# A change to a kernel

A Trainium2 kernel in Tile. Each change is traced through the code before it is run; then its result is given, and at the end why.

## The inputs

From the reference program:

~~~python
D_MODEL = 2048
BATCH = 1
SEQ = 256
DEPTH = 1
GLA_HEADS = 4
GLA_KEY_DIM = D_MODEL // 2
GLA_VAL_DIM = D_MODEL
GLA_HEAD_K = GLA_KEY_DIM // GLA_HEADS
GLA_HEAD_V = GLA_VAL_DIM // GLA_HEADS
GK_RANK = 16
GATE_LOGIT_NORMALIZER = 16.0
GLA_CHUNK = 64
DIFF_HEAD_DIM = 64
DIFF_HEADS = D_MODEL // (2 * DIFF_HEAD_DIM)
DIFF_QK_DIM = DIFF_HEADS * 2 * DIFF_HEAD_DIM
DIFF_VAL_DIM = DIFF_HEADS * 2 * DIFF_HEAD_DIM
Q_BLOCK = 128
SPLIT_SIZES = (
    GLA_KEY_DIM,
    GLA_KEY_DIM,
    GLA_VAL_DIM,
    GLA_VAL_DIM,
    GK_RANK,
    DIFF_QK_DIM,
    DIFF_QK_DIM,
    DIFF_VAL_DIM,
    DIFF_VAL_DIM,
    D_MODEL,
    D_MODEL,
)
N_IN = 4 * GLA_KEY_DIM // 2 + 2 * GLA_VAL_DIM + GK_RANK + 2 * DIFF_QK_DIM + 2 * DIFF_VAL_DIM + 2 * D_MODEL
EPS = 1e-6
kernel_name = "gla_diffattn_gated_hybrid"
_drawn_inputs = setup_inputs
def setup_inputs(seed: int = 0) -> dict:
    key = jax.random.key(seed)
    ks = jax.random.split(key, 13)
    f32 = jnp.float32
    x = jax.random.normal(ks[0], (BATCH, SEQ, D_MODEL), f32)
    pre_norm_g = 1.0 + 0.02 * jax.random.normal(ks[1], (DEPTH, D_MODEL), f32)
    post_norm_g = 1.0 + 0.02 * jax.random.normal(ks[2], (DEPTH, D_MODEL), f32)
    w_in = jax.random.normal(ks[3], (DEPTH, D_MODEL, N_IN), f32) * D_MODEL ** -0.5
    gla_gk_w2 = jax.random.normal(ks[4], (DEPTH, GK_RANK, GLA_KEY_DIM), f32) * GK_RANK ** -0.5
    gla_gk_b = 0.1 * jax.random.normal(ks[5], (DEPTH, GLA_KEY_DIM), f32)
    gla_norm_g = 1.0 + 0.02 * jax.random.normal(ks[6], (DEPTH, GLA_HEAD_V), f32)
    diff_lambda = 0.1 * jax.random.normal(ks[7], (DEPTH, 4, DIFF_HEAD_DIM), f32)
    diff_norm_g = 1.0 + 0.02 * jax.random.normal(ks[8], (DEPTH, 2 * DIFF_HEAD_DIM), f32)
    w_branch_a = jax.random.normal(ks[9], (DEPTH, GLA_VAL_DIM, D_MODEL), f32) * GLA_VAL_DIM ** -0.5
    w_branch_b = jax.random.normal(ks[10], (DEPTH, DIFF_VAL_DIM, D_MODEL), f32) * DIFF_VAL_DIM ** -0.5
    w_out = jax.random.normal(ks[11], (DEPTH, D_MODEL, D_MODEL), f32) * D_MODEL ** -0.5
    return {"x": x, "pre_norm_g": pre_norm_g, "post_norm_g": post_norm_g, "w_in": w_in,
            "gla_gk_w2": gla_gk_w2, "gla_gk_b": gla_gk_b, "gla_norm_g": gla_norm_g,
            "diff_lambda": diff_lambda, "diff_norm_g": diff_norm_g,
            "w_branch_a": w_branch_a, "w_branch_b": w_branch_b, "w_out": w_out}
def setup_inputs(seed=0):
    import zlib
    import numpy as np
    out = dict(_drawn_inputs(seed))
    spreads = {}
    factors = {}
    for name, (base, spread) in spreads.items():
        noise = np.random.default_rng([zlib.crc32(name.encode()), seed]).standard_normal(out[name].shape)
        drawn = base * np.exp(spread * noise) if base else spread * noise
        out[name] = __import__('jax').numpy.asarray(drawn.astype(out[name].dtype))
    for name, factor in factors.items():
        out[name] = (out[name] * factor).astype(out[name].dtype)
    return out
~~~

## The kernel

This version passes the check below.

~~~python
from contextlib import ExitStack
import concourse.bass as bass
from concourse import mybir
from concourse._compat import with_exitstack
F32 = mybir.dt.float32
F32R = mybir.dt.float32r
BF16 = mybir.dt.bfloat16
U8 = mybir.dt.uint8
AF = mybir.ActivationFunctionType
ALU = mybir.AluOpType
AX = mybir.AxisListType
P = 128
D = 2048
S = 256
KT = D // P
EPS = 1e-6
LAM_INIT = 0.2
LEVELS = (1, 2, 4, 8, 16, 32, 64)
VG = (416, 416, 416, 416, 400)
RANK = 16
AHEAD = 4
WARM = 8
def chunk_plan():
    plan = []
    at = 0
    for g, n in enumerate(VG):
        lr = RANK if g == 0 else 0
        plan.append((f"v{g}", "tok", "w_in", ([(6144, RANK)] if lr else []) + [(2048 + at, n - lr if lr else n)]))
        at += n - lr
    for hf in range(2):
        for name, base in (("k", 1024), ("q", 0)):
            for c in range(4):
                plan.append((f"{name}{hf}{c}", "chan", "w_in", [(base + 512 * hf + P * c, P)]))
    for g in range(4):
        plan.append((f"ag{g}", "tok", "w_in", [(4096 + 512 * g, 512)]))
    o = 6144 + RANK
    def heads(g):
        plan.append((f"dv{g}", "tok", "w_in", [(o + 4096 + 512 * g, 512)]))
        plan.append((f"bg{g}", "tok", "w_in", [(o + 6144 + 512 * g, 512)]))
        for pair in range(2):
            for n, name in enumerate(("dq", "dk")):
                for c in (2 * pair, 2 * pair + 1):
                    plan.append((f"{name}{g}{c}", "chan", "w_in", [(o + 2048 * n + 512 * g + P * c, P)]))
    def gate(br, f):
        plan.append((f"m{br}{f}", "chan", "w_in", [(o + 8192 + 2048 * br + P * f, P)]))
    def branch(br, f):
        plan.append((f"y{br}{f}", "chan", ("w_branch_a", "w_branch_b")[br], [(P * f, P)]))
    heads(0)
    heads(1)
    for f in range(KT):
        gate(0, f)
        branch(0, f)
    heads(2)
    heads(3)
    for f in range(KT):
        gate(1, f)
    for f in range(KT):
        branch(1, f)
    for g in range(4):
        plan.append((f"o{g}", "tok", "w_out", [(512 * g, 512)]))
    return plan
@with_exitstack
def hybrid_kernel(ctx: ExitStack, tc, xt, xn, preg, postg, w, w2, gkb, glag, lamv, diffg, ident_d, causal_d, lmask_d, out):
    nc = tc.nc
    pe, act, dve, pool, sp = nc.tensor, nc.scalar, nc.vector, nc.gpsimd, nc.sync
    const = ctx.enter_context(tc.tile_pool(name="const", bufs=1))
    wpool = ctx.enter_context(tc.tile_pool(name="wpool", bufs=3))
    big = ctx.enter_context(tc.tile_pool(name="big", bufs=32))
    small = ctx.enter_context(tc.tile_pool(name="small", bufs=2))
    psum = ctx.enter_context(tc.tile_pool(name="psum", bufs=4, space=bass.MemoryType.PSUM))
    count = [0]
    def u(shape, name, dtype=F32):
        count[0] += 1
        return big.tile(shape, dtype, tag="u", name=f"{name}_{count[0]}")
    def sm(shape, name, dtype=F32, bufs=2):
        count[0] += 1
        return small.tile(shape, dtype, tag=name, name=f"{name}_{count[0]}", bufs=bufs)
    def t2(shape, name):
        count[0] += 1
        return small.tile(shape, F32, tag="t2", name=f"{name}_{count[0]}", bufs=8)
    def ps(tag):
        count[0] += 1
        return psum.tile([P, 512], F32, tag=tag, name=f"{tag}_{count[0]}")
    def f32(ap):
        return ap.bitcast(F32)
    plan = chunk_plan()
    halves = []
    off = 0
    for key, kind, _, cols in plan:
        n = sum(c for _, c in cols)
        size = (4 if kind == "tok" else KT) * n
        for _ in range(KT // 4 if kind == "tok" else 1):
            halves += [(key, off, size, 0), (key, off, size, 1)]
            off += size * P
    ready = {}
    emitted = [0]
    raws = {}
    def emit_half():
        j = emitted[0]
        emitted[0] += 1
        key, at, size, h = halves[j]
        if h == 0:
            raws[at] = wpool.tile([P, 2048], F32, tag="raw", name=f"raw_{at}")
        raw = raws[at]
        src = w[at : at + P * size].rearrange("(p n) -> p n", p=P)
        n = size // 2
        fine = 2 if j == 0 else 1
        if h == 0:
            if j < 8:
                load_x(j)
            for a, b in ((0, n // 2), (n // 2, n), (n, size)) if j == 0 else ((0, n), (n, size)) if j < 8 else ((0, size),):
                sp.dma_start(raw[:, a:b], src[:, a:b])
            if j < 8:
                load_x(j + 1)
        if j < 8:
            prep_x(2 * j)
            if j:
                prep_x(2 * j + 1)
                square_x(j)
        if key == "o3" and j + 1 < len(halves):
            hi_t, lo_t = u([P, 1024], "keep", F32R), u([P, 1024], "keep", F32R)
        else:
            hi_t = wpool.tile([P, 1024], F32R, tag="hi", name=f"hi_{j}")
            lo_t = wpool.tile([P, 1024], F32R, tag="lo", name=f"lo_{j}")
        for i in range(fine):
            a, b = n * i // fine, n * (i + 1) // fine
            r = raw[:, n * h + a : n * h + b]
            act.activation(hi_t[:, a:b], r, AF.Copy)
            dve.tensor_tensor(out=lo_t[:, a:b], in0=r, in1=f32(hi_t[:, a:b]), op=ALU.subtract)
            if j == 0 and i == 0:
                prep_x(1)
                square_x(0)
        ready[j] = (key, hi_t, lo_t)
    used = [0]
    def take(key):
        j = used[0]
        used[0] += 1
        while emitted[0] < min(j + 1 + AHEAD, len(halves)):
            emit_half()
        name, hi, lo = ready.pop(j)
        assert name == key, (name, key)
        return hi, lo
    xh = [u([P, 4, S], "xh", F32R) for _ in range(4)]
    xl = [u([P, 4, S], "xl", F32R) for _ in range(4)]
    preg_s = const.tile([P, KT], F32, name="preg_s")
    pool.dma_start(preg_s, preg)
    act.preload_act_table_set("natural_log_exp_and_others")
    xraw = [u([P, 4, S], "xraw") for _ in range(4)]
    def load_x(i):
        sp.dma_start(xraw[i // 2][:, 2 * (i % 2) : 2 * (i % 2) + 2, :], xt[:, 2 * i : 2 * i + 2, :])
    def prep_x(kt):
        i, j = kt // 4, kt % 4
        src = xraw[i][:, j, :]
        g = preg_s[:, kt : kt + 1]
        hi = xh[i][:, j, :]
        act.activation(hi, src, AF.Copy, scale=g)
        dve.scalar_tensor_tensor(out=xl[i][:, j, :], in0=src, scalar=g, in1=f32(hi), op0=ALU.mult, op1=ALU.subtract)
    ssum = t2([P, 512], "ssum")
    def square_x(i):
        src = xraw[i // 2][:, 2 * (i % 2) : 2 * (i % 2) + 2, :].rearrange("p a t -> p (a t)")
        t = t2([P, 512], "xsq") if i else ssum
        act.activation(t, src, AF.Square)
        if i:
            pool.tensor_tensor(out=ssum, in0=ssum, in1=t, op=ALU.add)
    ident = const.tile([P, P], F32, name="ident")
    causal = const.tile([P, 3, P], F32, name="causal")
    lmask = const.tile([P, len(LEVELS) + 2, S], U8, name="lmask")
    w2_raw = u([P, 1024], "w2_raw")
    w2_s = u([P, 1024], "w2_s", F32R)
    pool.memset(w2_raw, 0.0)
    gkb_s = const.tile([P, 8], F32, name="gkb_s")
    glag_s = const.tile([P, 4], F32, name="glag_s")
    diffg_s = const.tile([P, 1], F32, name="diffg_s")
    lam_s = sm([P, 4, 64], "lam_s", bufs=1)
    def load_constants():
        for i in range(4):
            sp.dma_start(w2_raw[32 * i : 32 * i + RANK, :], w2)
        sp.dma_start(ident, ident_d)
        for t, src in ((gkb_s, gkb), (glag_s, glag), (diffg_s, diffg), (causal, causal_d)):
            sp.dma_start(t, src)
        sp.dma_start(lam_s, lamv.partition_broadcast(P))
        yield
        for n in range(0, len(LEVELS) + 2, 4):
            m = min(4, len(LEVELS) + 2 - n)
            t = u([P, 4, S], "lmask")
            sp.dma_start(t[:, :m, :], lmask_d[:, n : n + m, :])
            pool.tensor_copy(lmask[:, n : n + m, :], t[:, :m, :])
            yield
    ones = const.tile([P, P], F32, name="ones")
    dve.memset(ones, 1.0)
    warm = ps("bg")
    for _ in range(WARM):
        pe.matmul(warm[:, :P], ones, ones, start=True, stop=True)
    rstd = const.tile([P, 2], F32, name="rstd")
    half_rstd = const.tile([P, 2], F32, name="half_rstd")
    rstd_bc = const.tile([P, S], F32, name="rstd_bc")
    neg_lam = const.tile([P, 1], F32, name="neg_lam")
    neg_half = const.tile([P, 8], F32, name="neg_half")
    pool.memset(neg_half, -0.5)
    def rsqrt(dst, src):
        pool.tensor_tensor(out=dst, in0=src, in1=neg_half[:, : src.free_size()], op=ALU.pow)
    def norm():
        bank = ps("bg")
        for b in range(2):
            for i in range(2):
                c = S * i + P * b
                pe.matmul(bank[:, 2 * b : 2 * b + 2], ssum[:, c : c + P], ones[:, :2], start=i == 0, stop=i == 1)
        tot = sm([P, 2], "ssq2", bufs=1)
        dve.tensor_scalar(out=tot, in0=bank[:, :4].rearrange("p (b i) -> p b i", b=2)[:, :, 0], scalar1=1.0 / D, scalar2=EPS, op0=ALU.mult, op1=ALU.add)
        rsqrt(rstd, tot)
        dve.tensor_scalar(out=half_rstd, in0=rstd, scalar1=0.5, scalar2=None, op0=ALU.mult)
    def norm_row():
        bank = ps("bg")
        for b in range(2):
            diag = sm([P, P], "diag")
            dve.tensor_scalar(out=diag, in0=ident, scalar1=rstd[:, b : b + 1], scalar2=None, op0=ALU.mult)
            pe.matmul(bank[:, P * b : P * b + P], ones, diag, start=True, stop=True)
        dve.tensor_copy(rstd_bc, bank[:, :S])
    def lam():
        prod = sm([P, 2, 64], "lamp", bufs=1)
        for i in range(2):
            dve.tensor_tensor(out=prod[:, i, :], in0=lam_s[:, 2 * i, :], in1=lam_s[:, 2 * i + 1, :], op=ALU.mult)
        dots = sm([P, 2], "lamd", bufs=1)
        dve.tensor_reduce(out=dots, in_=prod, op=ALU.add, axis=AX.X)
        act.activation(dots, dots, AF.Exp)
        dve.tensor_scalar(out=neg_lam, in0=dots[:, 1:2], scalar1=dots[:, 0:1], scalar2=-LAM_INIT, op0=ALU.subtract, op1=ALU.add)
        dve.tensor_scalar(out=diffg_s, in0=diffg_s, scalar1=1.0 - LAM_INIT, scalar2=None, op0=ALU.mult)
    def x_ops(kt):
        return xh[kt // 4][:, kt % 4, :], xl[kt // 4][:, kt % 4, :]
    tasks = []
    DONE = object()
    latest = [None]
    def pump(n=1):
        with tc.issue_after(latest[0]):
            for task in tasks[:n]:
                if next(task, DONE) is DONE:
                    tasks.remove(task)
    def product(out, pairs, first, last):
        for n, (lhs, rhs) in enumerate(pairs):
            i = pe.matmul(out, lhs, rhs, start=first and n == 0, stop=last and n == len(pairs) - 1)
        return i.ins
    def token_major(key, n, ops, step=1):
        banks = [ps("mm"), ps("mm")]
        for q in range(8):
            hi, lo = take(key)
            for j in range(2):
                kt = 2 * q + j
                wh, wl = hi[:, n * j : n * j + n], lo[:, n * j : n * j + n]
                ah, al = ops(kt)
                for b in range(2):
                    t = slice(P * b, P * b + P)
                    latest[0] = product(banks[b][:, :n], ((ah[:, t], wh), (ah[:, t], wl), (al[:, t], wh)), kt == 0, kt == KT - 1)
            if q % 2:
                pump(step)
        return banks
    def channel_major(key, ops):
        o = ps("mm")[:, :S]
        for h in range(2):
            hi, lo = take(key)
            for j in range(8):
                kt = 8 * h + j
                wh, wl = hi[:, P * j : P * j + P], lo[:, P * j : P * j + P]
                ah, al = ops(kt)
                latest[0] = product(o, ((wh, ah), (wh, al), (wl, ah)), kt == 0, kt == KT - 1)
        return o
    def gate(bank, b, dst):
        t = t2([P, 512], "tanh")
        act.activation(t, bank, AF.Tanh, scale=half_rstd[:, b : b + 1])
        dve.scalar_tensor_tensor(out=dst, in0=t, scalar=1.0, in1=bank, op0=ALU.add, op1=ALU.mult)
    def split_out(bank, hi, lo, gain):
        act.activation(hi, bank, AF.Copy, scale=gain)
        dve.scalar_tensor_tensor(out=lo, in0=bank, scalar=gain, in1=f32(hi), op0=ALU.mult, op1=ALU.subtract)
    vh = [u([P, 2, 512], "vh", F32R) for _ in range(4)]
    vl = [u([P, 2, 512], "vl", F32R) for _ in range(4)]
    lr = const.tile([P, 2, P], F32, name="lr")
    pool.memset(lr, 0.0)
    gp = [u([P, 2, 4, P], "gp") for _ in range(2)]
    def forget_gate():
        bank = ps("bg")
        for b in range(2):
            pe.transpose(bank[:, P * b : P * b + P], lr[:, b, :], ident)
        top = t2([P, 512], "lrh").bitcast(F32R)
        lrt = sm([P, S], "lrt", F32R, bufs=1)
        act.activation(top[:, :S], bank[:, :S], AF.Copy)
        for i in (0, 64):
            act.activation(lrt[i : i + 32, :], bank[i : i + 32, :S], AF.Copy)
            r = slice(i + 32, i + 64)
            dve.tensor_tensor(out=lrt[r, :], in0=bank[r, :S], in1=f32(top[r, :S]), op=ALU.subtract)
        top = u([P, 1024], "w2h", F32R)
        r = slice(64, P)
        act.activation(w2_s[:64, :], w2_raw[:64, :], AF.Copy)
        act.activation(top[r, :], w2_raw[r, :], AF.Copy)
        dve.tensor_tensor(out=w2_s[r, :], in0=w2_raw[r, :], in1=f32(top[r, :]), op=ALU.subtract)
        yield
        for hf in range(2):
            for c in range(2):
                bank = ps("bg")
                for i in range(2):
                    ct = 4 * hf + 2 * c + i
                    o = bank[:, S * i : S * i + S]
                    pe.matmul(o, w2_s[:, P * ct : P * ct + P], lrt, start=True, stop=True)
                for i in range(2):
                    ct = 4 * hf + 2 * c + i
                    act.activation(gp[hf][:, :, 2 * c + i, :], bank[:, S * i : S * i + S].rearrange("p (b t) -> p b t", b=2), AF.Identity, bias=gkb_s[:, ct : ct + 1])
            yield
        e = [u([P, 1024], "e") for _ in range(2)]
        z = [t.rearrange("p b c t -> p (b c t)") for t in gp]
        for hf in range(2):
            act.activation(e[hf], z[hf], AF.Abs)
            yield
            act.activation(e[hf], e[hf], AF.Exp, scale=-1.0)
            yield
        for hf in range(2):
            act.activation(e[hf], e[hf], AF.Ln, bias=1.0)
        for hf in range(2):
            yield
            dve.scalar_tensor_tensor(out=z[hf], in0=z[hf], scalar=0.0, in1=e[hf], op0=ALU.min, op1=ALU.subtract)
    def evacuate(start, banks, n, lo):
        c0 = start
        while lo < n:
            h, c = c0 // 512, c0 % 512
            m = min(n - lo, 512 - c)
            for b in range(2):
                src, r = banks[b][:, lo : lo + m], rstd[:, b : b + 1]
                hi = vh[h][:, b, c : c + m]
                act.activation(hi, src, AF.Copy, scale=r)
                dve.scalar_tensor_tensor(out=vl[h][:, b, c : c + m], in0=src, scalar=r, in1=f32(hi), op0=ALU.mult, op1=ALU.subtract)
            lo += m
            c0 += m
    start = 0
    for g, n in enumerate(VG):
        if g == 1:
            tasks.append(load_constants())
        banks = token_major(f"v{g}", n, x_ops)
        if g == 0:
            norm()
            for b in range(2):
                for i in range(4):
                    act.activation(lr[:, b, 32 * i : 32 * i + RANK], banks[b][:, :RANK], AF.Copy, scale=rstd[:, b : b + 1])
            evacuate(0, banks, n, RANK)
            start = n - RANK
        else:
            evacuate(start, banks, n, 0)
            start += n
            if g == 2:
                with tc.issue_after(latest[0]):
                    norm_row()
                lam()
                tasks.append(forget_gate())
    att = [None, None]
    def view(t, off, *dims):
        base = t[:, 0:1] if len(t.shape) == 2 else t.rearrange("p a b c -> p (a b c)")[:, 0:1]
        return bass.AP(base.tensor, base.offset + off, [list(base.ap[0])] + [list(d) for d in dims])
    def gla_scores(hf, q, k):
        pre = gp[hf]
        suf = u([P, 2, 4, P], "suf")
        pool.memset(suf, 0.0)
        aall = u([P, 3, 2, P], "att")
        a = aall[:, :2]
        pool.memset(a, 0.0)
        bank = ps("bg")
        for b in range(2):
            for h in range(2):
                o = bank[:, P * (2 * b + h) : P * (2 * b + h) + P]
                for i in range(2):
                    pe.matmul(o, k[:, b, 2 * h + i, :], q[:, b, 2 * h + i, :], start=i == 0, stop=i == 1)
        dve.copy_predicated(a.rearrange("p b h t -> p (b h t)"), lmask[:, 7:9, :].rearrange("p a t -> p (a t)"), bank)
        yield
        for n, m in enumerate(LEVELS):
            segs = 256 // m
            late = ((512 - m, 2), (2 * m, segs), (1, m))
            early = ((512 + m, 2), (2 * m, segs), (1, m))
            xq = t2([P, 512], "xq")
            xk = t2([P, 512], "xk")
            xqv = xq.rearrange("p (b s m) -> p b s m", b=2, m=m)
            xkv = view(xk, 0, (m, 2), (2 * m, segs), (1, m))
            act.activation(xqv, view(pre, m, *late), AF.Exp, scale=1.0 / 16.0)
            dve.tensor_tensor(out=xqv, in0=xqv, in1=view(q, m, *late), op=ALU.mult)
            if m == 1:
                pool.tensor_copy(xkv, view(k, 0, *early))
            else:
                act.activation(xkv, view(suf, 0, *early), AF.Exp, scale=1.0 / 16.0)
                dve.tensor_tensor(out=xkv, in0=xkv, in1=view(k, 0, *early), op=ALU.mult)
            dve.tensor_tensor(out=view(suf, 0, *early), in0=view(suf, 0, *early), in1=view(pre, 2 * m - 1, (513 - 2 * m, 2), (2 * m, segs), (0, m)), op=ALU.add)
            dve.tensor_tensor(out=view(pre, m, *late), in0=view(pre, m, *late), in1=view(pre, m - 1, (513, 2), (2 * m, segs), (0, m)), op=ALU.add)
            yield
            bank = ps("bg")
            for h in range(2):
                o = bank[:, :S].rearrange("p (b h t) -> p b h t", b=2, h=2)[:, :, h, :]
                for i in range(2):
                    c = 2 * h + i
                    pe.matmul(o, xk[:, P * c : P * c + P], xq.rearrange("p (b c t) -> p b c t", b=2, c=4)[:, :, c, :], start=i == 0, stop=i == 1)
            dims = ((256 - m, 2), (2 * m, P // m), (1, m))
            dve.copy_predicated(view(aall, m, *dims), lmask[:, n, :].rearrange("p (b s m) -> p b s m", b=2, m=m), bank[:, :S].rearrange("p (b s m) -> p b s m", b=2, m=m))
            yield
        xq = t2([P, 512], "xq")
        xk = t2([P, 512], "xk")
        flat = "p c t -> p (c t)"
        act.activation(xq, pre[:, 1].rearrange(flat), AF.Exp, scale=1.0 / 16.0)
        dve.tensor_tensor(out=xq, in0=xq, in1=q[:, 1].rearrange(flat), op=ALU.mult)
        act.activation(xk, suf[:, 0].rearrange(flat), AF.Exp, scale=1.0 / 16.0)
        dve.tensor_tensor(out=xk, in0=xk, in1=k[:, 0].rearrange(flat), op=ALU.mult)
        yield
        bank = ps("bg")
        for h in range(2):
            for i in range(2):
                c = slice(P * (2 * h + i), P * (2 * h + i) + P)
                pe.matmul(bank[:, P * h : P * h + P], xk[:, c], xq[:, c], start=i == 0, stop=i == 1)
        act.activation(aall[:, 2].rearrange(flat), bank[:, :S], AF.Copy)
        ah, al = u([P, 3, 2, P], "ath", F32R), u([P, 3, 2, P], "atl", F32R)
        att[hf] = ah, al
        act.activation(ah, aall, AF.Copy)
        dve.tensor_tensor(out=al, in0=aall, in1=f32(ah), op=ALU.subtract)
        yield
    for hf in range(2):
        ts = {}
        for name in ("k", "q"):
            ts[name] = u([P, 2, 4, P], name)
            for c in range(4):
                o = channel_major(f"{name}{hf}{c}", x_ops).rearrange("p (b t) -> p b t", b=2)
                bc = rstd_bc.rearrange("p (b t) -> p b t", b=2)
                if name == "k":
                    dve.tensor_tensor(out=ts[name][:, :, c, :], in0=o, in1=bc, op=ALU.mult)
                else:
                    dve.scalar_tensor_tensor(out=ts[name][:, :, c, :], in0=o, scalar=1.0 / 16.0, in1=bc, op0=ALU.mult, op1=ALU.mult)
                pump(1)
        tasks.append(gla_scores(hf, ts["q"], ts["k"]))
    oah = [u([P, 2, 2, S], "oah", F32R) for _ in range(4)]
    oal = [u([P, 2, 2, S], "oal", F32R) for _ in range(4)]
    def gla_out(hf, gates):
        og = []
        for h in range(2):
            (ah, al), xh_, xl_ = att[hf], vh[2 * hf + h], vl[2 * hf + h]
            banks = [ps("bg"), ps("bg")]
            trio = lambda i, b: ((ah[:, i, h, :], xh_[:, b, :]), (ah[:, i, h, :], xl_[:, b, :]), (al[:, i, h, :], xh_[:, b, :]))
            product(banks[0], trio(0, 0), True, True)
            product(banks[1], trio(2, 0), True, False)
            product(banks[1], trio(1, 1), False, True)
            ssq = sm([P, 2], "gssq")
            junk = sm([P, 512], "junk", BF16, bufs=1)
            for b in range(2):
                act.activation(junk, banks[b], AF.Square, accum_out=ssq[:, b : b + 1])
            dve.tensor_scalar(out=ssq, in0=ssq, scalar1=1.0 / 512.0, scalar2=EPS, op0=ALU.mult, op1=ALU.add)
            rsqrt(ssq, ssq)
            dve.tensor_tensor(out=ssq, in0=ssq, in1=half_rstd, op=ALU.mult)
            o = gates[h]
            for b in range(2):
                dve.scalar_tensor_tensor(out=o[:, b, :], in0=banks[b], scalar=ssq[:, b : b + 1], in1=o[:, b, :], op0=ALU.mult, op1=ALU.mult)
            og.append(o)
            yield
        for j in range(4):
            bank = ps("bg")
            for h in range(2):
                for b in range(2):
                    pe.transpose(bank[:, P * (2 * h + b) : P * (2 * h + b) + P], og[h][:, b, P * j : P * j + P], ident)
            i = 2 * hf + j // 2
            hi = oah[i][:, j % 2].rearrange("p h t -> p (h t)")
            lo = oal[i][:, j % 2].rearrange("p h t -> p (h t)")
            split_out(bank, hi, lo, glag_s[:, j : j + 1])
            if j % 2:
                yield
    gates = []
    for g in range(4):
        banks = token_major(f"ag{g}", 512, x_ops)
        t = u([P, 2, 512], "ua")
        for b in range(2):
            gate(banks[b], b, t[:, b, :])
        gates.append(t)
        if g % 2:
            tasks.append(gla_out(g // 2, gates[g - 1 :]))
    obh, obl = [], []
    def diff_split(tq, tk):
        q2, kh, kl = u([P, 2, 2, S], "q2", F32R), u([P, 2, 2, S], "kh", F32R), u([P, 2, S], "kl", F32R)
        for m in range(2):
            own, other = slice(64 * m, 64 * m + 64), slice(64 - 64 * m, P - 64 * m)
            act.activation(q2[own, m], tq[own], AF.Copy)
            dve.tensor_tensor(out=q2[other, m], in0=tq[own], in1=f32(q2[own, m]), op=ALU.subtract)
            act.activation(kh[own, m], tk[own], AF.Copy)
            act.activation(kh[other, m], tk[own], AF.Copy)
            dve.tensor_tensor(out=kl[own], in0=tk[own], in1=f32(kh[own, m]), op=ALU.subtract)
        return q2, kh, kl
    def diff_pair(g, pair, tq, tk, vv, uu):
        oh, ol = obh[g], obl[g]
        q2, kh, kl = diff_split(tq, tk)
        cm = causal.rearrange("p a t -> p (a t)")
        cuts = ((0, P), (P, 3 * P))
        yield
        yield
        for h in (2 * pair, 2 * pair + 1):
            i2 = h % 2
            prob = [t2([P, 384], f"prob{m}") for m in range(2)]
            mx = sm([P, 4], "mx", bufs=3)
            z = sm([P, 4], "z", bufs=3)
            banks = [ps("bg"), ps("bg")]
            for b in range(2):
                lo, up = cuts[b]
                t, n = slice(P * b, P * b + P), up - lo
                for m in range(2):
                    pe.matmul(banks[m][:, lo:up], q2[:, m, i2, t], kh[:, m, i2, :n], start=True, stop=False)
                for m in range(2):
                    r = slice(64 * m, 64 * m + 64)
                    pe.matmul(banks[m][:, lo:up], q2[r, m, i2, t], kl[r, i2, :n], start=False, stop=True)
            for m in range(2):
                for b in range(2):
                    lo, up = cuts[b]
                    dve.tensor_tensor_reduce(out=prob[m][:, lo:up], in0=banks[m][:, lo:up], in1=cm[:, lo:up], scale=1.0, scalar=-3e38, op0=ALU.add, op1=ALU.max, accum_out=mx[:, 2 * m + b : 2 * m + b + 1])
            dve.tensor_scalar(out=mx, in0=mx, scalar1=-0.125, scalar2=None, op0=ALU.mult)
            for m in range(2):
                for b in range(2):
                    lo, up = cuts[b]
                    i = 2 * m + b
                    act.activation(prob[m][:, lo:up], prob[m][:, lo:up], AF.Exp, scale=0.125, bias=mx[:, i : i + 1], accum_out=z[:, i : i + 1])
            yield
            c = sm([P, 2], "c", bufs=2)
            dve.reciprocal(out=c, in_=z[:, 2:4])
            dve.scalar_tensor_tensor(out=c, in0=z[:, 0:2], scalar=neg_lam, in1=c, op0=ALU.mult, op1=ALU.mult)
            for b in range(2):
                lo, up = cuts[b]
                dve.scalar_tensor_tensor(out=prob[0][:, lo:up], in0=prob[1][:, lo:up], scalar=c[:, b : b + 1], in1=prob[0][:, lo:up], op0=ALU.mult, op1=ALU.add)
            yield
            bank = ps("bg")
            for i in range(3):
                pe.transpose(bank[:, P * i : P * i + P], prob[0][:, P * i : P * i + P], ident)
            wt = t2([P, 384], "wt")
            act.activation(wt, bank[:, :384], AF.Copy)
            yield
            if h % 2 == 0:
                og = t2([P, 2, 2, P], "ogb")
            bank = ps("bg")
            hv = slice(P * h, P * h + P)
            pe.matmul(bank[:, :P], wt[:, :P], vv[:, 0, hv], start=True, stop=True)
            pe.matmul(bank[:, P : 2 * P], wt[:, P : 2 * P], vv[:, 0, hv], start=True, stop=False)
            pe.matmul(bank[:, P : 2 * P], wt[:, 2 * P :], vv[:, 1, hv], start=False, stop=True)
            ssq = sm([P, 2], "dssq", bufs=2)
            junk = sm([P, P], "junkd", BF16, bufs=1)
            for b in range(2):
                act.activation(junk, bank[:, P * b : P * b + P], AF.Square, accum_out=ssq[:, b : b + 1])
            e = sm([P, 2], "de", bufs=2)
            dve.scalar_tensor_tensor(out=e, in0=z[:, 0:2], scalar=EPS, in1=z[:, 0:2], op0=ALU.mult, op1=ALU.mult)
            dve.scalar_tensor_tensor(out=e, in0=ssq, scalar=1.0 / 128.0, in1=e, op0=ALU.mult, op1=ALU.add)
            rsqrt(e, e)
            dve.tensor_tensor(out=e, in0=e, in1=half_rstd, op=ALU.mult)
            for b in range(2):
                dve.scalar_tensor_tensor(out=og[:, h % 2, b, :], in0=bank[:, P * b : P * b + P], scalar=e[:, b : b + 1], in1=uu[:, b, hv], op0=ALU.mult, op1=ALU.mult)
            yield
        bank = ps("bg")
        for i in range(2):
            for b in range(2):
                pe.transpose(bank[:, P * (2 * i + b) : P * (2 * i + b) + P], og[:, i, b, :], ident)
        hi = oh[:, 2 * pair : 2 * pair + 2, :].rearrange("p h t -> p (h t)")
        lo = ol[:, 2 * pair : 2 * pair + 2, :].rearrange("p h t -> p (h t)")
        split_out(bank, hi, lo, diffg_s)
        yield
    def diff_heads(g):
        banks = token_major(f"dv{g}", 512, x_ops)
        vv = u([P, 2, 512], "dv")
        for b in range(2):
            act.activation(vv[:, b, :], banks[b], AF.Copy, scale=rstd[:, b : b + 1])
        banks = token_major(f"bg{g}", 512, x_ops)
        uu = u([P, 2, 512], "ub")
        for b in range(2):
            gate(banks[b], b, uu[:, b, :])
        obh.append(u([P, 4, S], "obh", F32R))
        obl.append(u([P, 4, S], "obl", F32R))
        for pair in range(2):
            ts = []
            for name in ("dq", "dk"):
                t = t2([P, 2, S], name)
                for c in range(2):
                    o = channel_major(f"{name}{g}{2 * pair + c}", x_ops)
                    dve.tensor_tensor(out=t[:, c, :], in0=o, in1=rstd_bc, op=ALU.mult)
                    pump(1)
                ts.append(t)
            tasks.append(diff_pair(g, pair, ts[0], ts[1], vv, uu))
    def a_ops(kt):
        h, j = kt // 4, kt % 4
        i = 2 * (h // 2) + j // 2
        return oah[i][:, j % 2, h % 2, :], oal[i][:, j % 2, h % 2, :]
    def b_ops(kt):
        return obh[kt // 4][:, kt % 4, :], obl[kt // 4][:, kt % 4, :]
    def merge_gate(br, f, dst):
        o = channel_major(f"m{br}{f}", x_ops)
        dve.tensor_tensor(out=dst, in0=o, in1=rstd_bc, op=ALU.mult)
        act.activation(dst, dst, AF.Tanh, scale=0.5)
    diff_heads(0)
    diff_heads(1)
    part = [u([P, 4, S], "part") for _ in range(4)]
    for f in range(KT):
        t = sm([P, S], "mgate", bufs=3)
        merge_gate(0, f, t)
        pump(1)
        o = channel_major(f"y0{f}", a_ops)
        dve.scalar_tensor_tensor(out=part[f // 4][:, f % 4, :], in0=t, scalar=1.0, in1=o, op0=ALU.add, op1=ALU.mult)
        pump(1)
    diff_heads(2)
    diff_heads(3)
    gb = [u([P, 4, S], "gateb") for _ in range(4)]
    for f in range(KT):
        merge_gate(1, f, gb[f // 4][:, f % 4, :])
        pump(2)
    while tasks:
        pump()
    mh = [u([P, 4, S], "mh", F32R) for _ in range(4)]
    ml = [u([P, 4, S], "ml", F32R) for _ in range(4)]
    for f in range(KT):
        o = channel_major(f"y1{f}", b_ops)
        i, j = f // 4, f % 4
        t = gb[i][:, j, :]
        dve.scalar_tensor_tensor(out=t, in0=t, scalar=1.0, in1=o, op0=ALU.add, op1=ALU.mult)
        dve.tensor_tensor(out=t, in0=t, in1=part[i][:, j, :], op=ALU.add)
        hi = mh[i][:, j, :]
        act.activation(hi, t, AF.Copy, scale=0.5)
        dve.scalar_tensor_tensor(out=ml[i][:, j, :], in0=t, scalar=0.5, in1=f32(hi), op0=ALU.mult, op1=ALU.subtract)
    pg = [u([P, 1024], "pg") for _ in range(2)]
    for i in range(2):
        sp.dma_start(pg[i], postg[1024 * i : 1024 * i + 1024].partition_broadcast(P))
    xres = []
    for b in range(2):
        xres.append([])
        for i in range(2):
            t = u([P, 1024], "xres")
            sp.dma_start(t, xn[P * b : P * b + P, 1024 * i : 1024 * i + 1024])
            xres[b].append(t)
    yg = [[u([P, 1024], "yg") for _ in range(2)] for _ in range(2)]
    ssq = sm([P, 2, 5], "ossq", bufs=1)
    def m_ops(kt):
        return mh[kt // 4][:, kt % 4, :], ml[kt // 4][:, kt % 4, :]
    def square(b, bank, n, i):
        junk = sm([P, 512], "junk", BF16, bufs=1)
        act.activation(junk[:, :n], bank, AF.Square, accum_out=ssq[:, b, i : i + 1])
    def gain(b, bank, lo, n):
        c = slice(lo % 1024, lo % 1024 + n)
        dve.tensor_tensor(out=yg[b][lo // 1024][:, c], in0=bank, in1=pg[lo // 1024][:, c], op=ALU.mult)
    def subtotal(b, parts):
        r = sm([P, 1], "or", bufs=2)
        dve.tensor_reduce(out=r, in_=ssq[:, b, :parts], op=ALU.add, axis=AX.X)
        dve.tensor_scalar(out=r, in0=r, scalar1=1.0 / D, scalar2=EPS, op0=ALU.mult, op1=ALU.add)
        return r
    def last_part(b, bank, lo, n, i, r):
        square(b, bank, n, i)
        dve.scalar_tensor_tensor(out=r, in0=ssq[:, b, i : i + 1], scalar=1.0 / D, in1=r, op0=ALU.mult, op1=ALU.add)
        rsqrt(r, r)
        gain(b, bank, lo, n)
        for lo, up, mixed, queue in ((0, 512, False, sp), (512, 1024, False, act), (1024, 1536, False, sp), (1536, 2048, False, act)):
            c = slice(lo % 1024, lo % 1024 + up - lo)
            t, x = yg[b][lo // 1024][:, c], xres[b][lo // 1024][:, c]
            if mixed:
                act.activation(t, t, AF.Copy, scale=r)
                pool.tensor_tensor(out=t, in0=t, in1=x, op=ALU.add)
            else:
                dve.scalar_tensor_tensor(out=t, in0=t, scalar=r, in1=x, op0=ALU.mult, op1=ALU.add)
            queue.dma_start(out[P * b : P * b + P, lo:up], t)
    for g in range(3):
        banks = token_major(f"o{g}", 512, m_ops)
        for b in range(2):
            square(b, banks[b], 512, g)
            gain(b, banks[b], 512 * g, 512)
    bank = ps("mm")
    kept = []
    for q in range(8):
        kept.append(take("o3"))
        for j in range(2):
            wh, wl = (t[:, 512 * j : 512 * j + 512] for t in kept[q])
            ah, al = (t[:, :P] for t in m_ops(2 * q + j))
            product(bank, ((ah, wh), (ah, wl), (al, wh)), q + j == 0, q == 7 and j == 1)
    last_part(0, bank, 1536, 512, 3, subtotal(0, 3))
    for c in range(2):
        bank = ps("mm")
        for kt in range(KT):
            lo = 512 * (kt % 2) + 256 * c
            wh, wl = (t[:, lo : lo + 256] for t in kept[kt // 2])
            ah, al = (t[:, P:] for t in m_ops(kt))
            product(bank[:, :256], ((ah, wh), (ah, wl), (al, wh)), kt == 0, kt == KT - 1)
        if c == 0:
            square(1, bank[:, :256], 256, 3)
            gain(1, bank[:, :256], 1536, 256)
            r = subtotal(1, 4)
        else:
            last_part(1, bank[:, :256], 1792, 256, 4, r)
def kernel(**inputs):
    import numpy as np
    import concourse.bacc as bacc
    import concourse.tile as tile
    from concourse.bass_utils import run_bass_kernel_spmd
    a = {n: np.asarray(x) for n, x in inputs.items()}
    f = np.float32
    flip = lambda t: np.concatenate([t[:P], t[P:][::-1]], axis=0)
    x = flip(a["x"][0])
    mats = {n: a[n][0] for n in ("w_in", "w_branch_a", "w_branch_b", "w_out")}
    pieces = []
    for _, kind, src, cols in chunk_plan():
        m = np.concatenate([mats[src][:, c : c + n] for c, n in cols], axis=1) if len(cols) > 1 else mats[src][:, cols[0][0] : cols[0][0] + cols[0][1]]
        n = m.shape[1]
        t = m.reshape(KT, P, n).transpose(1, 0, 2)
        for q in range(4) if kind == "tok" else (None,):
            s = t if q is None else t[:, 4 * q : 4 * q + 4]
            pieces.append(np.ascontiguousarray(s).reshape(-1))
    w = np.concatenate(pieces)
    i = np.arange(P)
    low = i[None, :] <= i[:, None]
    causal = np.stack([np.where(low, 0.0, -1e30), np.zeros((P, P)), np.where(low.T, 0.0, -1e30)], axis=1).astype(f)
    lmask = np.zeros((P, len(LEVELS) + 2, S), f)
    for n, m in enumerate(LEVELS):
        for b in range(2):
            for c, t in enumerate(t for t in range(P) if (t // m) % 2 == 1 - b):
                ok = i // m == t // m + (1 if b else -1)
                for h in range(2):
                    lmask[:, n, 128 * b + 64 * h + c] = ok
    eye = np.eye(P, dtype=f)
    for r in range(2):
        lmask[:, len(LEVELS) + r] = np.concatenate([eye, eye], axis=1)
    arrays = {
        "xt": np.ascontiguousarray(x.T.reshape(KT, P, S).transpose(1, 0, 2)),
        "xn": np.ascontiguousarray(x),
        "preg": np.ascontiguousarray(a["pre_norm_g"][0].reshape(KT, P).T),
        "postg": np.ascontiguousarray(a["post_norm_g"][0]),
        "w": w,
        "w2": np.ascontiguousarray(a["gla_gk_w2"][0]),
        "gkb": np.ascontiguousarray(a["gla_gk_b"][0].reshape(8, P).T),
        "glag": np.ascontiguousarray(a["gla_norm_g"][0].reshape(4, P).T),
        "lamv": np.ascontiguousarray(a["diff_lambda"][0]),
        "diffg": np.ascontiguousarray(a["diff_norm_g"][0].reshape(P, 1)),
        "ident": np.eye(P, dtype=f),
        "causal": causal,
        "lmask": lmask,
    }
    nc = bacc.Bacc("TRN2", target_bir_lowering=False, num_devices=1)
    args = [nc.dram_tensor(f"in_{n}_dram", v.shape, mybir.dt.from_np(v.dtype), kind="ExternalInput").ap() for n, v in arrays.items()]
    args.append(nc.dram_tensor("out_0_dram", (S, D), F32, kind="ExternalOutput").ap())
    with tile.TileContext(nc) as tc:
        hybrid_kernel(tc, *args)
    r = run_bass_kernel_spmd(nc, [{f"in_{n}_dram": v for n, v in arrays.items()}], core_ids=[0])
    return flip(r.results[0]["out_0_dram"]).reshape(1, S, D)
~~~

## The check

Each version is built for the chip and then run in the instruction-level simulator with its race detector on. The run must end, and the outputs must be finite and agree with the reference within bounds. A version can fail by a data race, a semaphore race, a deadlock, NaN or inf, wrong values, a read of memory that it has not written, or a refusal by the build. The simulator fills memory that was never written with NaN and refuses most reads of bytes that still belong to an earlier tile. Tile gives a tile its slot at its first write; tiles of one tag take their slots in the order in which the code first writes them, while other ready work may be reordered; a deadlock over slots is found when the kernel is built.

## Change 1, to the kernel above

~~~diff
--- before.py
+++ after.py
@@ -272,9 +272,11 @@
         dve.scalar_tensor_tensor(out=lo, in0=bank, scalar=gain, in1=f32(hi), op0=ALU.mult, op1=ALU.subtract)
     vh = [u([P, 2, 512], "vh", F32R) for _ in range(4)]
     vl = [u([P, 2, 512], "vl", F32R) for _ in range(4)]
-    lr = const.tile([P, 2, P], F32, name="lr")
+    lr = u([P, 2, P], "lr")
     pool.memset(lr, 0.0)
     gp = [u([P, 2, 4, P], "gp") for _ in range(2)]
+    ones_r = const.tile([P, P], F32R, name="ones_r")
+    act.activation(ones_r, ones, AF.Copy)
     def forget_gate():
         bank = ps("bg")
         for b in range(2):
@@ -354,30 +356,38 @@
     def gla_scores(hf, q, k):
         pre = gp[hf]
         suf = u([P, 2, 4, P], "suf")
-        pool.memset(suf, 0.0)
         aall = u([P, 3, 2, P], "att")
         a = aall[:, :2]
-        pool.memset(a, 0.0)
-        bank = ps("bg")
-        for b in range(2):
-            for h in range(2):
-                o = bank[:, P * (2 * b + h) : P * (2 * b + h) + P]
-                for i in range(2):
-                    pe.matmul(o, k[:, b, 2 * h + i, :], q[:, b, 2 * h + i, :], start=i == 0, stop=i == 1)
-        dve.copy_predicated(a.rearrange("p b h t -> p (b h t)"), lmask[:, 7:9, :].rearrange("p a t -> p (a t)"), bank)
+        ah, al = u([P, 3, 2, P], "ath", F32R), u([P, 3, 2, P], "atl", F32R)
+        att[hf] = ah, al
+        flat3 = "p a h t -> p (a h t)"
+        es, eh, el = aall.rearrange(flat3), ah.rearrange(flat3), al.rearrange(flat3)
+        pairs = "p (g i t) -> p g i t"
+        def add_pairs(dst, src, n):
+            dst = dst.rearrange("p (g t) -> p g t", t=n)
+            src = src.rearrange(pairs, i=2, t=n)
+            pool.tensor_tensor(out=dst, in0=src[:, :, 0, :], in1=src[:, :, 1, :], op=ALU.add)
+        pool.tensor_tensor(out=suf, in0=q, in1=k, op=ALU.mult)
+        add_pairs(es[:, :512], suf.rearrange("p b c t -> p (b c t)"), P)
+        pool.memset(suf, 0.0)
         yield
         for n, m in enumerate(LEVELS):
             segs = 256 // m
             late = ((512 - m, 2), (2 * m, segs), (1, m))
             early = ((512 + m, 2), (2 * m, segs), (1, m))
             xq = t2([P, 512], "xq")
-            xk = t2([P, 512], "xk")
             xqv = xq.rearrange("p (b s m) -> p b s m", b=2, m=m)
-            xkv = view(xk, 0, (m, 2), (2 * m, segs), (1, m))
+            if m > 1:
+                xk = t2([P, 512], "xk")
+                xkv = view(xk, 0, (m, 2), (2 * m, segs), (1, m))
             act.activation(xqv, view(pre, m, *late), AF.Exp, scale=1.0 / 16.0)
             dve.tensor_tensor(out=xqv, in0=xqv, in1=view(q, m, *late), op=ALU.mult)
             if m == 1:
-                pool.tensor_copy(xkv, view(k, 0, *early))
+                pool.tensor_tensor(out=xqv, in0=xqv, in1=view(k, 0, *early), op=ALU.mult)
+                add_pairs(es[:, 512:], xq, 64)
+                act.activation(eh, es, AF.Copy)
+                dve.tensor_tensor(out=el, in0=es, in1=f32(eh), op=ALU.subtract)
+                pool.memset(a, 0.0)
             else:
                 act.activation(xkv, view(suf, 0, *early), AF.Exp, scale=1.0 / 16.0)
                 dve.tensor_tensor(out=xkv, in0=xkv, in1=view(k, 0, *early), op=ALU.mult)
@@ -385,11 +395,19 @@
             dve.tensor_tensor(out=view(pre, m, *late), in0=view(pre, m, *late), in1=view(pre, m - 1, (513, 2), (2 * m, segs), (0, m)), op=ALU.add)
             yield
             bank = ps("bg")
-            for h in range(2):
-                o = bank[:, :S].rearrange("p (b h t) -> p b h t", b=2, h=2)[:, :, h, :]
-                for i in range(2):
-                    c = 2 * h + i
-                    pe.matmul(o, xk[:, P * c : P * c + P], xq.rearrange("p (b c t) -> p b c t", b=2, c=4)[:, :, c, :], start=i == 0, stop=i == 1)
+            if m == 1:
+                yield
+                full = ps("bg")
+                for o, c in ((full, slice(0, 512)), (bank[:, :S], slice(512, 768))):
+                    pe.matmul(o, ones_r, eh[:, c], start=True, stop=False)
+                    pe.matmul(o, ones_r, el[:, c], start=False, stop=True)
+                dve.copy_predicated(a.rearrange("p b h t -> p (b h t)"), lmask[:, 7:9, :].rearrange("p a t -> p (a t)"), full)
+            else:
+                for h in range(2):
+                    o = bank[:, :S].rearrange("p (b h t) -> p b h t", b=2, h=2)[:, :, h, :]
+                    for i in range(2):
+                        c = 2 * h + i
+                        pe.matmul(o, xk[:, P * c : P * c + P], xq.rearrange("p (b c t) -> p b c t", b=2, c=4)[:, :, c, :], start=i == 0, stop=i == 1)
             dims = ((256 - m, 2), (2 * m, P // m), (1, m))
             dve.copy_predicated(view(aall, m, *dims), lmask[:, n, :].rearrange("p (b s m) -> p b s m", b=2, m=m), bank[:, :S].rearrange("p (b s m) -> p b s m", b=2, m=m))
             yield
@@ -407,8 +425,6 @@
                 c = slice(P * (2 * h + i), P * (2 * h + i) + P)
                 pe.matmul(bank[:, P * h : P * h + P], xk[:, c], xq[:, c], start=i == 0, stop=i == 1)
         act.activation(aall[:, 2].rearrange(flat), bank[:, :S], AF.Copy)
-        ah, al = u([P, 3, 2, P], "ath", F32R), u([P, 3, 2, P], "atl", F32R)
-        att[hf] = ah, al
         act.activation(ah, aall, AF.Copy)
         dve.tensor_tensor(out=al, in0=aall, in1=f32(ah), op=ALU.subtract)
         yield
@@ -469,8 +485,7 @@
         if g % 2:
             tasks.append(gla_out(g // 2, gates[g - 1 :]))
     obh, obl = [], []
-    def diff_split(tq, tk):
-        q2, kh, kl = u([P, 2, 2, S], "q2", F32R), u([P, 2, 2, S], "kh", F32R), u([P, 2, S], "kl", F32R)
+    def diff_split(tq, tk, q2, kh, kl):
         for m in range(2):
             own, other = slice(64 * m, 64 * m + 64), slice(64 - 64 * m, P - 64 * m)
             act.activation(q2[own, m], tq[own], AF.Copy)
@@ -478,13 +493,11 @@
             act.activation(kh[own, m], tk[own], AF.Copy)
             act.activation(kh[other, m], tk[own], AF.Copy)
             dve.tensor_tensor(out=kl[own], in0=tk[own], in1=f32(kh[own, m]), op=ALU.subtract)
-        return q2, kh, kl
-    def diff_pair(g, pair, tq, tk, vv, uu):
+        yield
+    def diff_pair(g, pair, q2, kh, kl, vv, uu):
         oh, ol = obh[g], obl[g]
-        q2, kh, kl = diff_split(tq, tk)
         cm = causal.rearrange("p a t -> p (a t)")
         cuts = ((0, P), (P, 3 * P))
-        yield
         yield
         for h in (2 * pair, 2 * pair + 1):
             i2 = h % 2
@@ -571,7 +584,9 @@
                     dve.tensor_tensor(out=t[:, c, :], in0=o, in1=rstd_bc, op=ALU.mult)
                     pump(1)
                 ts.append(t)
-            tasks.append(diff_pair(g, pair, ts[0], ts[1], vv, uu))
+            parts = u([P, 2, 2, S], "q2", F32R), u([P, 2, 2, S], "kh", F32R), u([P, 2, S], "kl", F32R)
+            tasks.insert(0, diff_split(*ts, *parts))
+            tasks.append(diff_pair(g, pair, *parts, vv, uu))
     def a_ops(kt):
         h, j = kt // 4, kt % 4
         i = 2 * (h // 2) + j // 2
~~~

### Trace

1. Hunks in order.
 - `lr` moves from `const` to tag `u` (32 slots of 4 KiB). `ones_r` is a new 512-byte F32R constant.
 - `gla_scores` prelude: `ath`/`atl` are made early. The diagonal becomes an elementwise product in `suf` and `aall`, and the prelude matmuls go.
 - Level m == 1: `xk` goes. Products fill `es[:, 512:]`, `eh`/`el` are made, and `a` is zeroed there.
 - Level m == 1 matmuls: an extra `yield`, banks `full` and `bank` (tag `bg`), and ones matmuls.
 - End of `gla_scores`: the late `ah, al` allocation goes.
 - `diff_split` becomes a generator put at the front of `tasks`. Its `q2`, `kh`, `kl` are handed to `diff_pair`, which loses one `yield`.

2. `lr` and `ones_r`. `pool.memset(lr, 0.0)` writes all of `lr` before the 16-column copies, and both transposes read it whole. `ones` is memset before the Copy into `ones_r`. Const shrinks by 1024 and grows by 512 bytes per partition, so space closes.

3. Diagonal indices. `suf` flat is b*512 + (2h+i)*128 + t. `add_pairs(..., P)` has g = 2b+h and sums i = 0, 1 into es[g*128 + t], which is `aall[:, :2]` as (b h t). A ones matmul gives every row the sum over partitions, which is k[t]·q[t]. Mask rows 7:9 are the identity per (b, h), so row t takes its own value. The removed matmuls' diagonal is the same number.

4. Level 1 indices. For m = 1, `late` is offset 1, ((511,2),(2,256),(1,1)): b = 0 gives odd positions, and b = 1 starts at 512 and gives even ones. `early` is ((513,2),(2,256),(1,1)): b = 0 even, b = 1 odd from 513. The product pairs q[2s+1] with k[2s], and q[2s] with k[2s+1]. The mask asks `i // m == t // m + (1 if b else -1)`, the same pairs. xq is b*256 + c*64 + s; with t = 64 the pair sum lands at b*128 + h*64 + s, the (b h t) layout the mask uses. No decay is missing: `suf` is 0 at this level, so the early factor is 1.

5. Are reads of `es` covered, and does the zeroing come too early? Prelude columns 0..511 plus 512..767 cover all 768 before `act.activation(eh, es, AF.Copy)`. The `memset(a)` follows the reads by ACT and DVE in code, and Tile orders the write after them. `memset(suf)` likewise follows `add_pairs`. Both `copy_predicated` calls come after the zeroing. `aall[:, 2]` keeps sums until the final `act.activation(aall[:, 2]...)` overwrites all of it, and `ah`/`al` are rewritten whole after the matmuls read them. No stale byte remains.

6. Operand legality. Pool touches only SBUF (`suf`, `q`, `k`, `xq`, `aall`). The matmuls take F32R on both sides. `full` is 512 fp32, exactly one 2 KiB bank. The Trainium skill's PSUM page says `first_mm` clears a whole bank's bits on the written quadrants; `full` and `bank` are different banks, each with one group open, so neither clears the other. hi + lo through ones keeps the split precision. Closed.

7. Does the added `yield` make `gla_out` or `a_ops` run early? `gla_scores` now takes 19 nexts. Scores 0 gets 8 in the hf = 1 loop and 11 in ag0..ag2. Scores 1 gets 5 in ag2/ag3, 8 in dv0/bg0 and 4 in pair 0, which is 17. Pair 1: split00 takes two pumps, scores 1 its last two. dv1: split01 two, out0 two; bg1: out0 three (5 done), out1 one; pair 0: out1 four, done. So `oah`/`oal` are written in code before `y00`. Each split stands at the front, ahead of its `diff_pair`. With `pump(2)` it is still the first of the two. Order closes.

8. Slots of `u`, live in code order, as `q2/kh/kl` now start earlier.
 - At `ub0`: x 8, v 8, gp1, k1, q1, suf1, att1, ath/atl 4, ua 4, dv0, ub0 = 31.
 - At split00: next 17 of scores 1 was the last read of gp1, k1, q1 and suf1, so 27 + 3 = 30.
 - At split01: att1 is gone, so 29 + 3 = 32. Exactly full.
 - out0 then frees vh/vl 0–1 and ath0/atl0 before it first writes `oah`. After out1: x 8, oa 8, dv/ub 4, two splits 6 = 26. split10 makes 29.
 - y0 loop, f = 0: the first pump runs split11, 32. Then `part[0]` is first written: 33.

9. Is 33 a deadlock? `part[0]` needs a release that does not depend on it. dp00 has done two nexts. The pump after y00 only finishes split11. f = 1 gives nexts 3 and 4, and f = 2 gives 5 (after m02) and 6 (after y02). Next 6 holds the h = 1 score matmuls, the last reads of dp00's `q2`, `kh`, `kl`. What must run first: y00, y01, y02 matmuls hold three of four `mm` banks, since their DVE reads wait on `part[0]`. `mgate` has bufs=3, and f = 0, 1, 2 hold exactly three. `issue_after` binds next 6's PE work only to y02's last matmul, which needs neither a fourth `mgate` nor `part[0]`. dp00's other tiles are `t2`, `sm` and `bg`, and no `u` first write stands between. Since other ready work may be reordered past the blocked DVE write, next 6 runs, three slots come free and `part[0]` proceeds. It closes, by a margin of one `mm` bank and no `mgate`.

10. The second crest. After next 6: 30. `part[1]` at f = 4: 31. The pump after it runs dp00's next 10, which first writes `obh0` and `obl0`: 33. `obl0` blocks, holding one `bg` bank. dp01 starts at f = 5 and reaches its next 6 at f = 8, before `part[2]`. It needs two `bg` banks at once, so three of four, and writes no `u` tile before then. y04..y07 write `part[1]`, which has its slot. dp01's last score matmuls free three slots, so `obl0` goes on. `part[2]` then makes 31.

11. Later: dp01's end frees dv0/ub0; y0's end frees the 8 `oa` tiles. In the gate loop: x 8, part 4, ob 6, dv/ub 4, splits 21 and 30 (6), gb0 = 29; split31 makes 32; dp21's next 6 at f = 2 frees three before gb1. The tail with `keep` is unaltered, as `while tasks` empties the list first. `t2` pressure falls, because `dq`/`dk` are consumed sooner.

12. Weighing. The values match index by index, every new read has a writer, and Tile orders the reuse. The riskiest access is the first write of `part[0]` with 32 slots taken. The line that closes it is dp00's `pe.matmul(banks[m][:, lo:up], q2[r, m, i2, t], kl[r, i2, :n], ...)` at h = 1, reachable without it. The remaining danger is a slot deadlock at the build if the scheduler does less reordering than that. The forecast is a pass.

Verdict before the run: it passes the check (chance of passing: 75 in 100).

### Result

The version passed the check.

## Why change 1 passed

A near version deadlocked:

~~~text
DeadlockException: Deadlock detected!
Tile prob1_255_4516 (needed by I-4531, InstCustomDveAnt from kernel.py::522) is waiting for a slot of tag 't2' of pool 'small' (bufs=8); all of that tag's slots are held by dk_189_3483, dk_232_4162, dk_252_4454, dq_185_3354, dq_226_4028, dq_242_4311, ogb_247_4438, prob0_254_4515.
Tile mm_327_5670 (needed by I-5677, InstMatmult from kernel.py::240) is waiting for a slot of tag 'mm' of pool 'psum' (bufs=4); all of that tag's slots are held by mm_299_5232, mm_313_5393, mm_319_5526, mm_325_5602.
[cut]
~~~

From that version to this one:

~~~diff
--- before.py
+++ after.py
@@ -486,6 +486,5 @@
             tasks.append(gla_out(g // 2, gates[g - 1 :]))
     obh, obl = [], []
-    def diff_split(tq, tk):
-        q2, kh, kl = u([P, 2, 2, S], "q2", F32R), u([P, 2, 2, S], "kh", F32R), u([P, 2, S], "kl", F32R)
+    def diff_split(tq, tk, q2, kh, kl):
         for m in range(2):
             own, other = slice(64 * m, 64 * m + 64), slice(64 - 64 * m, P - 64 * m)
@@ -495,11 +494,9 @@
             act.activation(kh[other, m], tk[own], AF.Copy)
             dve.tensor_tensor(out=kl[own], in0=tk[own], in1=f32(kh[own, m]), op=ALU.subtract)
-        return q2, kh, kl
-    def diff_pair(g, pair, tq, tk, vv, uu):
+        yield
+    def diff_pair(g, pair, q2, kh, kl, vv, uu):
         oh, ol = obh[g], obl[g]
-        q2, kh, kl = diff_split(tq, tk)
         cm = causal.rearrange("p a t -> p (a t)")
         cuts = ((0, P), (P, 3 * P))
-        yield
         yield
         for h in (2 * pair, 2 * pair + 1):
@@ -588,5 +585,7 @@
                     pump(1)
                 ts.append(t)
-            tasks.append(diff_pair(g, pair, ts[0], ts[1], vv, uu))
+            parts = u([P, 2, 2, S], "q2", F32R), u([P, 2, 2, S], "kh", F32R), u([P, 2, S], "kl", F32R)
+            tasks.insert(0, diff_split(*ts, *parts))
+            tasks.append(diff_pair(g, pair, *parts, vv, uu))
     def a_ops(kt):
         h, j = kt // 4, kt % 4
~~~

The riskiest place is tag `t2`, with eight slots. The near version split `tq` and `tk` inside `diff_pair`. While the first pair (group 0, pair 0) worked on its second head, three later pairs still held `dq` and `dk`: 185/189, 226/232 and 242/252, six slots. With `ogb_247` and `prob0_254` that makes eight, so `prob1_255` was the ninth.

Those six are freed only by later `diff_pair` tasks, whose splits first write `q2` in tag `u`. The running pair's `obh` comes before that in `u`, and it needs the probabilities that `prob1` blocks. By the rule given under the check that tiles of one tag are first written in code order, that likely closes the cycle. The `mm` line is likely a consequence; the message is cut.

Here `tasks.insert(0, diff_split(*ts, *parts))` runs each split at the next pump, before any further `diff_pair` step. By the second head of that first pair, all four splits are already issued, so no `dq` or `dk` need hold `t2`; its own `ogb`, two `prob` and one `wt` fit. The cost is three `u` slots per early split: 33 wanted against 32 at `part[0]`, relieved when the first pair's second-head scores are done.

On a chip. No chip run of this version is shown, and a pass in the simulator leaves that open.

The trace in hindsight. The forecast was right. Step 11 holds the deciding point, "`t2` pressure falls, because `dq`/`dk` are consumed sooner", but only as a clause: the eight slots were never counted, and step 12 names `part[0]` as riskiest. Steps 7 to 10 recount correctly: 19 nexts for `gla_scores`, 32 slots at the second split, 33 at `part[0]`, release at the first pair's sixth next. Step 9 rested on a guess that ready work passes the blocked DVE write; the pass fits it but does not show the schedule. The pass settles the doubts over a `u` deadlock at `part[0]` and `obl`, and over the level 1 values.

To carry over. When tasks that read pooled tiles are queued and an added step delays them, count the slots of that tag held by every task still waiting, and check that none of their releases sits behind a first write which the blocked tile itself must feed.
